# A change to a kernel

A Trainium2 kernel in Tile for eight cores. Each change is traced through the code before it is run; then its result is given, and at the end why.

## The inputs

From the reference program:

~~~python
D_MODEL = 1024
BATCH = 1
SEQ = 1024
DEPTH = 2
N_MIXERS = 2
N_LAYERS_A = (DEPTH + 1) // 2
N_LAYERS_B = DEPTH // 2
D_FF = 4 * D_MODEL
EPS = 1e-6
CHUNK = 128
A_WIDTH = 2 * D_MODEL
A_GROUPS = 8
A_GROUP_DIM = A_WIDTH // A_GROUPS
B_HEADS = 16
B_HEAD_DIM = D_MODEL // B_HEADS
Q_BLOCK = 128
kernel_name = "hybrid_gmlp_stickbreaking_trunk"
_drawn_inputs = setup_float32
def setup_float32(seed: int = 0) -> dict:
    key = jax.random.key(0)
    ks = jax.random.split(key, 16)
    f32 = jnp.float32
    def nrm(k, shape, scale):
        return jax.random.normal(k, shape, f32) * scale
    x = jax.random.normal(ks[0], (BATCH, SEQ, D_MODEL), f32)
    norm_mix_pre = 1.0 + nrm(ks[1], (DEPTH, D_MODEL), 0.02)
    norm_mix_post = 1.0 + nrm(ks[2], (DEPTH, D_MODEL), 0.02)
    norm_ffn_pre = 1.0 + nrm(ks[3], (DEPTH, D_MODEL), 0.02)
    norm_ffn_post = 1.0 + nrm(ks[4], (DEPTH, D_MODEL), 0.02)
    a_w_in = nrm(ks[5], (N_LAYERS_A, D_MODEL, 2 * A_WIDTH), D_MODEL ** -0.5)
    a_v_g = 1.0 + nrm(ks[6], (N_LAYERS_A, A_WIDTH), 0.02)
    a_v_b = nrm(ks[7], (N_LAYERS_A, A_WIDTH), 0.02)
    a_w_s = nrm(ks[8], (N_LAYERS_A, A_GROUPS, CHUNK, CHUNK), CHUNK ** -0.5)
    a_b_s = 1.0 + nrm(ks[9], (N_LAYERS_A, A_GROUPS, CHUNK), 0.01)
    a_w_out = nrm(ks[10], (N_LAYERS_A, A_WIDTH, D_MODEL), A_WIDTH ** -0.5)
    b_w_qkv = nrm(ks[11], (N_LAYERS_B, D_MODEL, 3 * D_MODEL), D_MODEL ** -0.5)
    b_w_out = nrm(ks[12], (N_LAYERS_B, D_MODEL, D_MODEL), D_MODEL ** -0.5)
    mlp_w1 = nrm(ks[13], (DEPTH, D_MODEL, D_FF), D_MODEL ** -0.5)
    mlp_w2 = nrm(ks[14], (DEPTH, D_FF, D_MODEL), D_FF ** -0.5)
    return {"x": x, "norm_mix_pre": norm_mix_pre, "norm_mix_post": norm_mix_post,
            "norm_ffn_pre": norm_ffn_pre, "norm_ffn_post": norm_ffn_post,
            "a_w_in": a_w_in, "a_v_g": a_v_g, "a_v_b": a_v_b, "a_w_s": a_w_s,
            "a_b_s": a_b_s, "a_w_out": a_w_out, "b_w_qkv": b_w_qkv, "b_w_out": b_w_out,
            "mlp_w1": mlp_w1, "mlp_w2": mlp_w2}
def setup_float32(seed=0):
    import zlib
    import numpy as np
    out = dict(_drawn_inputs(seed))
    spreads = {}
    factors = {'norm_mix_post': 2.898,
     'norm_ffn_pre': 3.342,
     'norm_ffn_post': 10.38,
     'a_v_g': 33.901,
     'a_v_b': 33.476,
     'a_b_s': 49.698}
    for name, (base, spread) in spreads.items():
        noise = np.random.default_rng([zlib.crc32(name.encode()), seed]).standard_normal(out[name].shape)
        drawn = base * np.exp(spread * noise) if base else spread * noise
        out[name] = __import__('jax').numpy.asarray(drawn.astype(out[name].dtype))
    for name, factor in factors.items():
        out[name] = (out[name] * factor).astype(out[name].dtype)
    return out
def setup_inputs():
    return {k: jnp.asarray(v).astype(jnp.bfloat16) for k, v in setup_float32(0).items()}
~~~

## The kernel

This version passes the check below.

~~~python
import contextlib
from concourse import bass, mybir
BF = mybir.dt.bfloat16
F32 = mybir.dt.float32
I32 = mybir.dt.int32
ACT = mybir.ActivationFunctionType
ALU = mybir.AluOpType
EPS = 1e-6
GROUP = [list(range(8))]
AXES = ("core_a", "core_b", "hbm")
NP = 4
PT = 256
OT = 32
def input_shard_spec():
    return {
        "a_v_g": (None, AXES),
        "a_v_b": (None, AXES),
        "a_w_s": (None, AXES, None, None),
        "a_b_s": (None, AXES, None),
        "a_w_out": (None, AXES, None),
        "mlp_w1": (None, None, AXES),
        "mlp_w2": (None, AXES, None),
        "b_w_out": (None, AXES, None),
    }
DELTA = {}
class Plan:
    def __init__(self, slots):
        self.tasks = []
        self.filler = None
        self.group = "start"
        self.slots = {k: [0.0] * n for k, n in slots.items()}
    def add(self, eng, dur, fn, deps=(), prio=5.0, acq=(), rel=(), lat=None, tab=None):
        name = fn.__qualname__ if fn is not None else "-"
        name = [n for n in name.split(".") if n not in ("<locals>", "fn", "_body")][-1]
        prio += DELTA.get(self.group, 0.0) + DELTA.get(self.group + "." + name, 0.0)
        t = dict(group=self.group, name=name, eng=eng, dur=dur, fn=fn, deps=[d for d in deps if d is not None], prio=prio, acq=acq, rel=rel,
                 lat=lat, tab=tab, id=len(self.tasks), end=None)
        self.tasks.append(t)
        return t
    def run(self):
        free, todo, order, table, sent = {}, list(self.tasks), [], None, ()
        while todo:
            best = None
            for t in todo:
                ok = True
                ready = 0.0
                for d in t["deps"]:
                    if d["end"] is None:
                        ok = False
                        break
                    lat = d["lat"] if d["lat"] is not None else (0.13 if d["eng"] == t["eng"] else 0.25)
                    ready = max(ready, d["end"] + (0.0 if d["eng"] == t["eng"] == "pe" else lat))
                if not ok:
                    continue
                for r in t["acq"]:
                    if not self.slots[r]:
                        ok = False
                        break
                    ready = max(ready, min(self.slots[r]) + 0.25)
                if not ok:
                    continue
                if t["eng"] == "dma" and t["deps"] and t["deps"][-1] is sent:
                    best = ((), max(ready, free.get("dma", 0.0)), t, "dma", t["dur"])
                    break
                if t["eng"] == "any":
                    sa, sd = max(ready, free.get("act", 0.0)), max(ready, free.get("dve", 0.0))
                    eng, dur = ("act", sc(t["dur"])) if sa + sc(t["dur"]) <= sd + ve(t["dur"]) else ("dve", ve(t["dur"]))
                else:
                    eng, dur = t["eng"], t["dur"] and t["dur"] + (1.3 if t["tab"] and t["tab"] != table else 0.0)
                est = max(ready, free.get(eng, 0.0))
                if dur is None:
                    dur = max(0.4, free.get("dma", 0.0) - est) + 0.35
                key = (int(est * 10 + 0.5), t["prio"], t["id"])
                if best is None or key < best[0]:
                    best = (key, est, t, eng, dur)
            _, est, t, eng, dur = best
            sent = t if t["dur"] is None else None
            if t["eng"] == "any":
                t["any"] = eng
            t["eng"], t["dur"] = eng, dur
            table = t["tab"] or table
            for r in t["acq"]:
                self.slots[r].remove(min(self.slots[r]))
            t["end"] = est + t["dur"]
            free[t["eng"]] = t["end"]
            for r in t["rel"]:
                self.slots[r].append(t["end"])
            todo.remove(t)
            order.append((est, t["id"], t))
        self.length = max(t["end"] for t in self.tasks)
        last = 2.5
        for t in sorted((t for t in self.tasks if t["eng"] == "pe"), key=lambda t: t["end"]):
            gap = t["end"] - t["dur"] - last
            if gap > 0.7 and t["group"] != "fin3":
                n = int(0.5 * (gap - 0.2) / 0.066)
                order.append((t["end"] - t["dur"] - 0.01, -1, dict(fn=lambda n=n: self.filler(n))))
            last = t["end"]
        for _, _, t in sorted(order, key=lambda o: (o[0], o[1])):
            if "any" in t:
                t["fn"](t["any"])
            elif t["fn"] is not None:
                t["fn"]()
def pe(cols):
    return cols / 1950.0 + 0.01
def sc(n):
    return 0.06 + n * 0.00083
def ve(n, rate=1.0):
    return 0.065 + n * 0.00104 * rate
def kernel(tc, ins, outs):
    nc = tc.nc
    out = outs[0]
    with contextlib.ExitStack() as es:
        es.enter_context(tc.manual_schedule())
        _body(tc, nc, ins, out, es)
def _body(tc, nc, ins, out, es):
    const = es.enter_context(tc.sbuf_pool(name="const", bufs=1))
    wp = es.enter_context(tc.sbuf_pool(name="wp", bufs=1))
    act = es.enter_context(tc.sbuf_pool(name="act", bufs=1))
    sm = es.enter_context(tc.sbuf_pool(name="sm", bufs=4))
    ps = es.enter_context(tc.psum_pool(name="ps", bufs=1))
    xin = []
    def load_x(c):
        t = act.tile([128, 1024], BF, name="xin", tag="xin", bufs=9)
        nc.sync.dma_start(out=t[:], in_=ins["x"][0, 128 * c:128 * c + 128, :])
        xin.append(t)
    load_x(0)
    load_x(1)
    pid = nc.partition_id()
    w_in = ins["a_w_in"][0].rearrange("(k p) n -> p k n", p=128)
    wv = wp.tile([128, 8, 256], BF, name="wv")
    nc.sync.dma_start(out=wv[:], in_=w_in[:, :, bass.ds(pid * 256 + 2048, 256)])
    gn = const.tile([64, 128], BF, name="gn")
    for n, key in enumerate(("norm_mix_pre", "norm_ffn_pre", "norm_mix_post", "norm_ffn_post")):
        nc.scalar.dma_start(out=gn[16 * n:16 * n + 16, :], in_=ins[key].rearrange("i (b p) -> (i b) p", p=128))
    load_x(2)
    load_x(3)
    for c in range(4, 8):
        load_x(c)
    wu = wp.tile([128, 8, 256], BF, name="wu")
    nc.sync.dma_start(out=wu[:], in_=w_in[:, :, bass.ds(pid * 256, 256)])
    xow = act.tile([128, 1024], BF, name="xow", tag="xin", bufs=9)
    for p in range(NP):
        nc.sync.dma_start(out=xow[OT * p:OT * p + OT, :], in_=ins["x"][0, bass.ds(pid * OT + PT * p, OT), :])
    wsn = const.tile([128, 128], BF, name="wsn")
    nc.sync.dma_start(out=wsn[:], in_=ins["a_w_s"][0, 0])
    vg = const.tile([128, 256], BF, name="vg")
    nc.sync.dma_start(out=vg[:], in_=ins["a_v_g"][0, :].partition_broadcast(128))
    r2l = const.tile([2, 256], BF, name="r2l")
    nc.vector.memset(r2l[:], 1.0)
    nc.sync.dma_start(out=r2l[0:1, :], in_=ins["a_v_b"][0:1, :])
    r2r = const.tile([2, 256], BF, name="r2r")
    for c in range(2):
        nc.sync.dma_start(out=r2r[1:2, 128 * c:128 * c + 128], in_=ins["a_b_s"][0, 0:1, :])
    woa = wp.tile([128, 2, 1024], BF, name="woa")
    nc.sync.dma_start(out=woa[:], in_=ins["a_w_out"][0].rearrange("(k p) n -> p k n", p=128))
    wf = [wp.tile([128, 8192], BF, name=f"wf{i}", tag=f"wf{i}", bufs=1) for i in range(2)]
    w1 = [w[:, 0:4096].rearrange("p (k n) -> p k n", k=8) for w in wf]
    w2 = [w[:, 4096:8192].rearrange("p (k n) -> p k n", k=4) for w in wf]
    wqkv = wp.tile([128, 8, 3, 128], BF, name="wqkv")
    wob = wp.tile([128, 1024], BF, name="wob")
    wq3 = ins["b_w_qkv"][0].rearrange("(k p) n -> p k n", p=128)
    def after(t, src):
        nc.vector.tensor_copy(out=t, in_=src)
    def load_part(dst, dram, src):
        after(dst[0:1, 0, 0:1], src)
        nc.sync.dma_start(out=dst, in_=dram)
    def load_w1(i, half, src):
        sl = slice(4 * half, 4 * half + 4)
        load_part(w1[i][:, sl, :], ins["mlp_w1"][i].rearrange("(k p) n -> p k n", p=128)[:, sl, :], src)
    def load_w2(i, half, src):
        sl = slice(2 * half, 2 * half + 2)
        load_part(w2[i][:, sl, :], ins["mlp_w2"][i].rearrange("(k p) n -> p k n", p=128)[:, sl, :], src)
    def load_qkv(n, src):
        load_part(wqkv[:, :, n, :], wq3[:, :, bass.ds(pid * 128 + 1024 * n, 128)], src)
    def load_wob(src):
        after(wob[0:1, 0:1], src)
        nc.sync.dma_start(out=wob[:], in_=ins["b_w_out"][0])
    ident = const.tile([128, 128], BF, name="ident")
    nc.gpsimd.memset(ident[:], 0.0)
    nc.gpsimd.affine_select(out=ident[:], in_=ident[:], compare_op=ALU.not_equal, fill=1.0, base=0,
                            pattern=[[-1, 128]], channel_multiplier=1)
    tri = const.tile([128, 128], BF, name="tri")
    nc.gpsimd.memset(tri[:], 1.0)
    nc.gpsimd.affine_select(out=tri[:], in_=tri[:], compare_op=ALU.is_ge, fill=0.0, base=0,
                            pattern=[[1, 128]], channel_multiplier=-1)
    negm = const.tile([128, 128], BF, name="negm")
    nc.gpsimd.memset(negm[:], 0.0)
    nc.gpsimd.affine_select(out=negm[:], in_=negm[:], compare_op=ALU.is_gt, fill=-30000.0, base=0,
                            pattern=[[-1, 128]], channel_multiplier=1)
    ones_c = const.tile([128, 1], BF, name="ones_c")
    nc.vector.memset(ones_c[:], 1.0)
    avg = const.tile([128, 1], BF, name="avg")
    nc.vector.memset(avg[:], 1.0 / 1024.0)
    avgs = const.tile([128, 128], BF, name="avgs")
    nc.vector.memset(avgs[:], 1.0 / 1024.0)
    mhalf = const.tile([128, OT], F32, name="mhalf")
    nc.vector.memset(mhalf[:], -0.5)
    ident_f = const.tile([128, 128], F32, name="ident_f")
    nc.vector.tensor_copy(out=ident_f[:], in_=ident[:])
    sel = const.tile([OT, 4, OT], F32, name="sel")
    nc.vector.tensor_copy(out=sel[:], in_=ident_f[0:OT, 0:OT].unsqueeze(1).broadcast_to([OT, 4, OT]))
    epst = const.tile([128, 1], F32, name="epst")
    nc.vector.memset(epst[:], EPS)
    wct = const.tile([128, 128], BF, name="wct")
    zeros = const.tile([128, 1024], BF, name="zeros")
    nc.gpsimd.memset(zeros[:], 0.0)
    gt = const.tile([128, 64], F32, name="gt")
    def gain(n, i, width):
        return gt[:, 16 * n + 8 * i:16 * n + 8 * i + 8].unsqueeze(2).broadcast_to([128, 8, width])
    def mm_tile(shape):
        return ps.tile(shape, F32, name="mm", tag="mm", bufs=3)
    def tr_tile(shape):
        return ps.tile(shape, BF, name="tr", tag="tr", bufs=2)
    def coll(p, dst, src, inc_kw, shared_in=False, part=0):
        with tc.collective(replica_groups=GROUP, shared_outs=[dst], shared_ins=[src] if shared_in else [],
                           sems=1, stream=("p", p, part)) as cc:
            inc = cc.remote_dma_broadcast_einops(dst, src, remote_sem=cc.sems[0], **inc_kw)
            cc.wait_inc(cc.sems[0], inc, acquire=[dst], acquire_for_writing=[src] if shared_in else [])
    misc = ps.tile([128, 512], F32, name="misc", tag="misc", bufs=1)
    turn = dict(st=0, po=0)
    def st_tile():
        turn["st"] = (turn["st"] + 1) % 4
        return misc[:, 256 + OT * turn["st"]:256 + OT * turn["st"] + OT]
    def po_tile():
        turn["po"] = 1 - turn["po"]
        return misc[:, 128 * turn["po"]:128 * turn["po"] + 128]
    plan = Plan(dict(mm=3, tr=2, pz=2, po=2, st=4, att=4, snd=3, hg=5, uT=4, gT=2, hid=2, rl=2, oT=2, h0=4, xs=2, vT=2, xr=2))
    add = plan.add
    def filler(n):
        for _ in range(n):
            nc.tensor.matmul(misc[:, 384:512], lhsT=ident[:], rhs=ident[:], start=True, stop=True)
    plan.filler = filler
    V = {}
    def load(us, fn, deps=()):
        return add("dma", us, fn, deps, lat=2.5)
    dx = [load(0.8, None) for _ in range(2)]
    dwv = load(1.7, None)
    dgn = load(0.2, None)
    dx += [load(0.8, None) for _ in range(6)]
    dwu = load(1.7, None)
    dxow = load(0.8, None)
    dsp = load(0.6, None)
    dwoa = load(1.7, None)
    h0 = [act.tile([128, 8, PT], BF, name="h0", tag="h0", bufs=4) for _ in range(NP)]
    def gains_fn():
        pg = tr_tile([128, 64])
        nc.tensor.transpose(pg[:], gn[:], ident[0:64, 0:64])
        nc.vector.tensor_copy(out=gt[:], in_=pg[:])
    tg = add("pe", 0.2, gains_fn, [dgn], prio=0, acq=["tr"], rel=["tr"], lat=0.5)
    th0 = []
    tv, tst = [], []
    def sq0(p, c):
        def fn():
            if c == 0:
                V["ss", p] = sm.tile([128, 2], F32, name="ss0", tag="ss0")
            junk = act.tile([128, 1024], BF, name="junk", bufs=2)
            nc.scalar.activation(out=junk[:], in_=xin[2 * p + c][:], func=ACT.Square, accum_out=V["ss", p][:, c:c + 1])
        return fn
    def pow0(p, c):
        def fn():
            t = sm.tile([128, 1], F32, name="t0", tag="t0")
            nc.gpsimd.tensor_scalar(out=t[:], in0=V["ss", p][:, c:c + 1], scalar1=1.0 / 1024, scalar2=EPS, op0=ALU.mult, op1=ALU.add)
            V["r0", p, c] = sm.tile([128, 1], F32, name="r0", tag="r0")
            nc.gpsimd.tensor_tensor(out=V["r0", p, c][:], in0=t[:], in1=mhalf[:, 0:1], op=ALU.pow)
        return fn
    def scale0(p, c):
        def fn():
            V["xs", p, c] = act.tile([128, 1024], BF, name="xs", bufs=2)
            nc.vector.tensor_scalar(out=V["xs", p, c][:], in0=xin[2 * p + c][:], scalar1=V["r0", p, c][:], scalar2=None, op0=ALU.mult)
        return fn
    def trans0(p, c):
        def fn():
            V["pt", p, c] = tr_tile([128, 8, 128])
            for k in range(8):
                nc.tensor.transpose(V["pt", p, c][:, k, :], V["xs", p, c][:, 128 * k:128 * k + 128], ident[:])
        return fn
    def evac0(p, c):
        def fn():
            for b in ((0, 4), (4, 8)) if p == 0 else ((0, 8),):
                nc.vector.tensor_tensor(out=h0[p][:, b[0]:b[1], 128 * c:128 * c + 128], in0=V["pt", p, c][:, b[0]:b[1], :],
                                        in1=gain(0, 0, 128)[:, b[0]:b[1], :], op=ALU.mult)
        return fn
    def vmm(p, c):
        def fn():
            pv = V["pv", p, c] = mm_tile([128, 256])
            for k in range(8):
                nc.tensor.matmul(pv[:], lhsT=h0[p][:, k, 128 * c:128 * c + 128], rhs=wv[:, k, :], start=(k == 0), stop=(k == 7))
        return fn
    def vgelu(p, c):
        def fn():
            V["vf", p, c] = act.tile([128, 256], F32, name="vf", tag="vf", bufs=8)
            nc.scalar.activation(out=V["vf", p, c][:], in_=V["pv", p, c][:], func=ACT.Gelu)
        return fn
    def vstat(p, c):
        def fn():
            if c == 0:
                V["st", p] = sm.tile([128, 2, 6], F32, name="bst", tag="bst")
            nc.vector.bn_stats(out=V["st", p][:, c, :], in_=V["vf", p, c][:])
        return fn
    def stat_coll(p):
        def fn():
            V["sr", p] = act.tile([128, 2, 8, 6], F32, name="sr", tag="sr", bufs=4)
            coll(p, V["sr", p][:], V["st", p][:], dict(repeat="R p c s -> S p c R s"))
        return fn
    def umm(p, b):
        def fn():
            if b == 0:
                V["pu", p] = mm_tile([128, 2, PT])
            for k in range(8):
                nc.tensor.matmul(V["pu", p][:, b, :], lhsT=wu[:, k, 128 * b:128 * b + 128], rhs=h0[p][:, k, :], start=(k == 0), stop=(k == 7))
        return fn
    def ugelu(p):
        def fn():
            V["uT", p] = act.tile([128, 2, PT], BF, name="uT", bufs=4)
            nc.scalar.activation(out=V["uT", p][:], in_=V["pu", p][:], func=ACT.Gelu)
        return fn
    tug = []
    for p in range(NP):
        plan.group = f"v{p}"
        s = [add("act", 0.95, sq0(p, 0), [dx[2 * p]], prio=1)]
        s.append(add("act", 0.95, sq0(p, 1), [dx[2 * p + 1], s[0]], prio=1))
        r = [add("pool", 0.7, pow0(p, c), [s[c]], prio=1) for c in range(2)]
        ev = []
        for c in range(2):
            t = add("dve", ve(1024, 0.26), scale0(p, c), [r[c]], prio=1, acq=["xs"])
            t = add("pe", 0.6, trans0(p, c), [t, tg], prio=1, acq=["tr"], rel=["xs"])
            t = add("dve", ve(1024), evac0(p, c), [t, tg], prio=1, rel=["tr"])
            ev.append(t)
        th0.append(ev)
        vs = []
        for c in range(2):
            t = add("pe", pe(2048), vmm(p, c), [ev[c], dwv], prio=2 + 0.1 * p, acq=["mm"])
            t = add("act", sc(256), vgelu(p, c), [t], prio=0.5, rel=["mm"], tab="gelu")
            vs.append(add("dve", ve(256), vstat(p, c), [t] + vs, prio=0.5))
        t = add("pool", None, stat_coll(p), vs, prio=1, lat=0.37)
        tst.append(add("dma", 0.2, None, [t], prio=0, lat=0.8))
        plan.group = f"u{p}"
        t1 = add("pe", pe(2048), umm(p, 0), ev + [dwu], prio=2.15 + 0.1 * p, acq=["mm"])
        t2 = add("pe", pe(2048), umm(p, 1), [t1], prio=2.15 + 0.1 * p)
        tug.append(add("act", sc(512), ugelu(p), [t2], prio=1, rel=["mm"], tab="gelu"))
    xT = [act.tile([128, 8, OT], F32, name=f"xT{p}") for p in range(NP)]
    def resid_pe():
        V["ptx"] = tr_tile([128, 8, 128])
        for k in range(8):
            nc.tensor.transpose(V["ptx"][:, k, :], xow[:, 128 * k:128 * k + 128], ident[:])
    def resid_cp():
        for p in range(NP):
            nc.vector.tensor_copy(out=xT[p][:], in_=V["ptx"][:, :, OT * p:OT * p + OT])
    plan.group = "resid"
    t = add("pe", 0.6, resid_pe, [dxow], prio=2.12, acq=["tr"])
    tres = add("dve", 1.4, resid_cp, [t], prio=2.12, rel=["tr"])
    def sp_trans():
        V["pw"] = tr_tile([128, 128])
        nc.tensor.transpose(V["pw"][:], wsn[:], ident[:])
    def sp_mask():
        nc.vector.tensor_tensor(out=wct[:], in0=V["pw"][:], in1=tri[:], op=ALU.mult)
    def sp_sum():
        V["prs"] = ps.tile([128, 128], F32, name="prs", tag="pz", bufs=2)
        nc.tensor.matmul(V["prs"][0:1, :], lhsT=ones_c[:], rhs=wct[:], start=True, stop=True)
    def sp_row():
        nc.vector.tensor_copy(out=r2r[0:1, :].rearrange("o (c t) -> o c t", c=2), in_=V["prs"][0:1, :].unsqueeze(1).broadcast_to([1, 2, 128]))
    t = add("pe", 0.12, sp_trans, [dsp], prio=2.06, acq=["tr"])
    t = add("dve", 0.2, sp_mask, [t], prio=1.5, rel=["tr"])
    t = add("pe", 0.12, sp_sum, [t], prio=2.0, acq=["pz"])
    tsp = add("dve", 0.33, sp_row, [t], prio=1.5, rel=["pz"])
    dw = {}
    def V_m(key, p):
        return lambda: V["m", key, p][0:1, 0, 0:1]
    sr00 = lambda p: V["sr", p][0:1, 0, 0, 0:1]
    dw["w1", 0] = [load(1.6, lambda h=h: load_w1(0, h, sr00(h)), [tst[h]]) for h in range(2)]
    dw["w2", 0] = [load(1.6, lambda h=h: load_w2(0, h, sr00(2 + h)), [tst[2 + h]]) for h in range(2)]
    def project(p, key, nk, lhs, rhs, deps, prio, cut=False):
        def pmm(j):
            def fn():
                pm = V["pm", p, j] = mm_tile([128, 2, PT])
                for b in range(2):
                    for k in range(nk):
                        nc.tensor.matmul(pm[:, b, :], lhsT=lhs(k, 2 * j + b), rhs=rhs(k), start=(k == 0), stop=(k == nk - 1))
            return fn
        def evac(j):
            def fn(eng):
                if ("snd", key, p) not in V:
                    V["snd", p] = V["snd", key, p] = act.tile([128, 8, 8, OT], BF, name="snd", tag="snd", bufs=3)
                src = V["pm", p, j][:].rearrange("p b (s t) -> p s b t", s=8)
                cp = nc.scalar.copy if eng == "act" else nc.vector.tensor_copy
                cp(out=V["snd", p][:, :, 2 * j:2 * j + 2, :], in_=src)
            return fn
        def red(b0, b1):
            def fn():
                if b0 == 0:
                    V["m", key, p] = act.tile([128, 8, OT], BF, name="rs", tag="rs", bufs=4)
                coll(p, V["m", key, p][:, b0:b1].rearrange("p b t -> p (b t)"), V["snd", p][:, :, b0:b1].rearrange("p s b t -> p s (b t)"),
                     dict(reduce="R p S f -> S p f", op=ALU.add), shared_in=True, part=b0)
            return fn
        plan.group = f"proj{key}{p}"
        ev, first, arr = [], [], []
        for j in range(4):
            t = add("pe", pe(2 * nk * PT), pmm(j), deps + first, prio=prio, acq=["mm", "snd"] if j == 0 else ["mm"])
            first = first or [t]
            ev.append(add("any", 512, evac(j), [t], prio=prio - 0.5,
                          rel=["mm"]))
            if j == 3 or (cut and j == 1):
                t = add("pool", None, red(0 if j == 1 or not cut else 4, 2 * j + 2), ev[0:2] if j == 1 else ev[2:4] if cut else ev, prio=0, lat=0.37)
                arr.append(add("dma", 1.46 if cut else 2.91, None, [t], prio=0, rel=["snd"] if j == 3 else [], lat=0.75))
        return arr[-1], ev[-1]
    def bc(r):
        return r.unsqueeze(1).broadcast_to([128, 8, OT])
    def mean_sq(p, src, dep, prio, wide=False):
        def sqf():
            V["sq", p] = sm.tile([128, 8, OT], BF, name="sq", tag="sq")
            nc.scalar.activation(out=V["sq", p][:], in_=src()[:], func=ACT.Square)
        def ones():
            pq = V["pq", p] = st_tile()
            for b in range(8):
                nc.tensor.matmul(pq[0:OT, 0:1], lhsT=V["sq", p][:, b, :], rhs=avg[:], start=(b == 0), stop=(b == 7))
        def ones_wide():
            pq = V["pq", p] = st_tile()
            for b in range(8):
                nc.tensor.matmul(pq, lhsT=avgs[:], rhs=V["sq", p][:, b, :], start=(b == 0), stop=(b == 7))
        t = add("act", sc(256) + 0.03, sqf, [dep], prio=prio)
        return add("pe", 0.29, ones_wide if wide else ones, [t], prio=prio, acq=["st"])
    def rsqrt(p, src, dep, scaled=None):
        def eps():
            V["t", p] = sm.tile([128, 1], F32, name="tp", tag="tp")
            bias = V[scaled, "eps"] if scaled else epst
            nc.scalar.activation(out=V["t", p][0:OT, :], in_=V["pq", p][0:OT, 0:1], func=ACT.Identity, bias=bias[0:OT, 0:1])
        def power():
            V["rp", p] = sm.tile([128, 1], F32, name="rp", tag="rp")
            nc.gpsimd.tensor_tensor(out=V["rp", p][0:OT, :], in0=V["t", p][0:OT, :], in1=mhalf[0:OT, 0:1], op=ALU.pow)
        t = mean_sq(p, src, dep, 0)
        t = add("act", 0.15, eps, [t, V[scaled, "task"] if scaled else None], prio=0, rel=["st"])
        return add("pool", 0.55, power, [t], prio=0)
    def rms(p, src, dep, scaled=None):
        def spread():
            pr = st_tile()
            nc.tensor.matmul(pr, lhsT=V["rp", p][0:OT, :].broadcast_to([OT, 128]), rhs=ident_f[0:OT, 0:OT], start=True, stop=True)
            V["r", p] = pr
        t = rsqrt(p, src, dep, scaled)
        return add("pe", 0.28, spread, [t], prio=0, acq=["st"])
    def root(p, src, dep, scaled=None):
        def eps_add():
            V["te", p] = sm.tile([128, OT], F32, name="te", tag="te")
            nc.vector.tensor_tensor(out=V["te", p][:], in0=V["pq", p], in1=V[scaled, "eps"][:], op=ALU.add)
        def sqrt():
            V["t", p] = sm.tile([128, OT], F32, name="rr", tag="rr")
            if scaled:
                nc.scalar.activation(out=V["t", p][:], in_=V["te", p][:], func=ACT.Sqrt)
            else:
                nc.scalar.activation(out=V["t", p][:], in_=V["pq", p], func=ACT.Sqrt, bias=epst[:])
        def recip():
            V["r", p] = sm.tile([128, OT], F32, name="ri", tag="ri")
            nc.vector.reciprocal(out=V["r", p][:], in_=V["t", p][:])
        t = mean_sq(p, src, dep, 0, wide=True)
        if scaled:
            t = add("dve", 0.12, eps_add, [t, V[scaled, "task"]], prio=0, rel=["st"])
        t = add("act", 0.2, sqrt, [t], prio=0, rel=[] if scaled else ["st"], tab="sqrt")
        return add("dve", 0.13, recip, [t], prio=0)
    def post(p, key, n, i, arr, scaled=None):
        def gm():
            V["t1", p] = sm.tile([128, 8, OT], F32, name="t1", tag="t1")
            nc.vector.tensor_tensor(out=V["t1", p][:], in0=V["m", key, p][:], in1=gain(n, i, OT), op=ALU.mult)
        def nm():
            V["t2", p] = sm.tile([128, 8, OT], F32, name="t2", tag="t2")
            nc.vector.tensor_tensor(out=V["t2", p][:], in0=V["t1", p][:], in1=bc(V["r", p]), op=ALU.mult)
        def upd():
            nc.vector.tensor_tensor(out=xT[p][:], in0=xT[p][:], in1=V["t2", p][:], op=ALU.add)
        plan.group = f"post{n}{i}{p}"
        r = (rms if i else root)(p, lambda: V["m", key, p], arr, scaled)
        t1 = add("dve", ve(256), gm, [arr], prio=0.1)
        t = add("dve", ve(256), nm, [t1, r], prio=0, rel=["st"] if i else [])
        return add("dve", ve(256), upd, [t, tres], prio=0)
    def gather(p, key, t):
        def fn():
            hg = V["hg", key, p] = act.tile([128, 8, 8, OT], BF, name="hg", tag="hg", bufs=5)
            coll(p, hg[:].rearrange("p r b t -> p r (b t)"), V["h", p][:].rearrange("p b t -> p (b t)"), dict(repeat="R p f -> S p R f"))
        t = add("pool", None, fn, [t], prio=0, acq=["hg"], lat=0.37)
        return add("dma", 1.46, None, [t], prio=0, lat=0.75)
    def pre(p, i, dep):
        def gx():
            V["t3", p] = sm.tile([128, 8, OT], F32, name="t3", tag="t1")
            nc.vector.tensor_tensor(out=V["t3", p][:], in0=xT[p][:], in1=gain(0, i, OT), op=ALU.mult)
        def nx():
            V["h", p] = sm.tile([128, 8, OT], BF, name="hs", tag="hs")
            nc.vector.tensor_tensor(out=V["h", p][:], in0=V["t3", p][:], in1=bc(V["r", p]), op=ALU.mult)
        plan.group = f"pre{p}"
        r = rms(p, lambda: xT[p], dep)
        t1 = add("dve", ve(256), gx, [dep], prio=0.1)
        t = add("dve", ve(256), nx, [t1, r], prio=0, rel=["st"])
        return gather(p, "m", t)
    def pre_ffn(p, i, dep):
        key = ("f", i, p)
        def gx():
            V["h", p] = sm.tile([128, 8, OT], BF, name="hs", tag="hs")
            nc.vector.tensor_tensor(out=V["h", p][:], in0=xT[p][:], in1=gain(1, i, OT), op=ALU.mult)
        m, n = (OT, 1) if i else (128, OT)
        def factor():
            t = sm.tile([128, OT], F32, name="fe", tag="fe")
            nc.vector.tensor_scalar(out=t[0:m, 0:n], in0=V["pq", p][0:m, 0:n], scalar1=EPS, scalar2=None, op0=ALU.add)
            V[key, "eps"] = sm.tile([128, OT], F32, name="fr", tag="fr", bufs=6)
            nc.vector.scalar_tensor_tensor(out=V[key, "eps"][0:m, 0:n], in0=t[0:m, 0:n], scalar=EPS, in1=t[0:m, 0:n],
                                           op0=ALU.mult, op1=ALU.mult)
        plan.group = f"preffn{i}{p}"
        t = add("dve", ve(256), gx, [dep], prio=0)
        t = gather(p, ("f", i), t)
        r = mean_sq(p, lambda: xT[p], dep, 0.2, wide=i == 0)
        V[key, "task"] = add("dve", 0.3, factor, [r], prio=0.2, rel=["st"])
        V["x", p] = dep
        return t
    mv = sm.tile([128, 8, 2], F32, name="mv", bufs=1)
    tv = sm.tile([128, 8], F32, name="tv", bufs=1)
    rv = sm.tile([128, 8], F32, name="rv", bufs=1)
    def aggr(p):
        def fn():
            for c in range(2):
                nc.vector.bn_aggr(out=mv[:, 2 * p + c, :], in_=V["sr", p][:, c].rearrange("p r s -> p (r s)"))
            nc.vector.tensor_scalar(out=tv[:, 2 * p:2 * p + 2], in0=mv[:, 2 * p:2 * p + 2, 1], scalar1=EPS, scalar2=None, op0=ALU.add)
        return fn
    def rvpow(p):
        def fn():
            nc.gpsimd.tensor_tensor(out=rv[:, 2 * p:2 * p + 2], in0=tv[:, 2 * p:2 * p + 2], in1=mhalf[:, 0:2], op=ALU.pow)
        return fn
    def vnorm(p, c):
        def fn():
            i = 2 * p + c
            V["wcs", i] = sm.tile([128, 128], BF, name="wcs", tag="wcs")
            nc.vector.tensor_scalar(out=V["wcs", i][:], in0=wct[:], scalar1=rv[:, i:i + 1], scalar2=None, op0=ALU.mult)
            V["vn", i] = sm.tile([128, 256], BF, name="vn", tag="vn")
            nc.vector.scalar_tensor_tensor(out=V["vn", i][:], in0=V["vf", p, c][:], scalar=mv[:, i, 0:1], in1=vg[:], op0=ALU.subtract, op1=ALU.mult)
        return fn
    def mix(p):
        def fn():
            pm = V["mix", p] = mm_tile([128, 2, PT])
            for b in range(2):
                nc.tensor.matmul(pm[:, b, :], lhsT=r2l[:, 128 * b:128 * b + 128], rhs=r2r[:], start=True, stop=False)
                for c in range(2):
                    nc.tensor.matmul(pm[:, b, 128 * c:128 * c + 128], lhsT=V["vn", 2 * p + c][:, 128 * b:128 * b + 128],
                                     rhs=V["wcs", 2 * p + c][:], start=False, stop=c == 1)
        return fn
    def gate(p):
        def fn():
            V["gT", p] = act.tile([128, 2, PT], BF, name="gT", bufs=2)
            nc.vector.tensor_tensor(out=V["gT", p][:], in0=V["mix", p][:], in1=V["uT", p][:], op=ALU.mult)
        return fn
    thg = {}
    for p in range(NP):
        plan.group = f"mix{p}"
        t = add("dve", 0.4, aggr(p), [tst[p]], prio=0.9 + 0.1 * p)
        t = add("pool", 0.7, rvpow(p), [t], prio=0)
        vn = [add("dve", 0.6, vnorm(p, c), [t, tsp], prio=0.9 + 0.1 * p) for c in range(2)]
        t = add("pe", 0.75, mix(p), vn + [tug[p]], prio=1.5 + 0.1 * p, acq=["mm"])
        t = add("dve", ve(512), gate(p), [t, tug[p]], prio=0.9 + 0.1 * p, rel=["mm"])
        arr, _ = project(p, "a", 2, lambda k, b: woa[:, k, 128 * b:128 * b + 128], lambda k, p=p: V["gT", p][:, k, :], [t, dwoa], 1.5 + 0.1 * p)
        ma = V_m("a", p)
        if p < 3:
            dw["qkv"] = dw.get("qkv", []) + [load(0.8, lambda n=p, ma=ma: load_qkv(n, ma()), [arr])]
        else:
            dw["wob"] = [load(0.8, lambda ma=ma: load_wob(ma()), [arr])]
        t = post(p, "a", 2, 0, arr)
        thg[p] = pre_ffn(p, 0, t)
    def ffn(p, i, tin, prio):
        def hmm(j, b):
            def fn():
                hg = V["hg", ("f", i), p]
                if b == 0:
                    V["ph", p, j] = mm_tile([128, 2, PT])
                f = 128 * (2 * j + b)
                for k in range(8):
                    nc.tensor.matmul(V["ph", p, j][:, b, :], lhsT=w1[i][:, k, f:f + 128], rhs=hg[:, :, k, :], start=(k == 0), stop=(k == 7))
            return fn
        def relu(j):
            def fn():
                V["rl", p, j] = act.tile([128, 2, PT], BF, name="rl", bufs=2)
                nc.scalar.activation(out=V["rl", p, j][:], in_=V["ph", p, j][:], func=ACT.Relu)
            return fn
        def sqr(j):
            def fn():
                if ("hid", i, p) not in V:
                    V["hid", p] = V["hid", i, p] = act.tile([128, 4, PT], BF, name="hid", bufs=2)
                rl = V["rl", p, j]
                nc.vector.tensor_tensor(out=V["hid", p][:, 2 * j:2 * j + 2, :], in0=rl[:], in1=rl[:], op=ALU.mult)
            return fn
        plan.group = f"ffn{i}{p}"
        sq, first = [], []
        for j in range(2):
            t = add("pe", pe(2048), hmm(j, 0), [tin] + first + dw["w1", i], prio=prio, acq=["mm", "hid"] if j == 0 else ["mm"])
            first = [t]
            t = add("pe", pe(2048), hmm(j, 1), [t], prio=prio, rel=["hg"] if j == 1 else [])
            t = add("act", sc(512), relu(j), [t], prio=prio, acq=["rl"], rel=["mm"])
            sq.append(add("dve", ve(512, 0.52), sqr(j), [t], prio=prio, rel=["rl"]))
        arr, _ = project(p, ("f", i), 4, lambda k, b: w2[i][:, k, 128 * b:128 * b + 128], lambda k: V["hid", p][:, k, :],
                         sq + dw["w2", i], prio, cut=p == 3 and i == 1)
        plan.tasks[arr["id"]]["rel"] = arr["rel"] + ["hid"]
        return arr
    for p in range(NP):
        arr = ffn(p, 0, thg[p], 3 + 0.1 * p)
        mf = V_m(("f", 0), p)
        fn, key = (load_w1, "w1") if p < 2 else (load_w2, "w2")
        dw[key, 1] = dw.get((key, 1), []) + [load(1.6, lambda fn=fn, h=p % 2, mf=mf: fn(1, h, mf()), [arr])]
        t = post(p, ("f", 0), 3, 0, arr, scaled=("f", 0, p))
        thg[p] = pre(p, 1, t)
    kT = act.tile([128, 1024], BF, name="kT")
    vN = act.tile([128, 8, 128], BF, name="vN")
    qT = act.tile([128, 2, 1024], BF, name="qT")
    nc.gpsimd.memset(qT[64:128, 0], 0.0)
    nc.gpsimd.memset(qT[0:64, 1], 0.0)
    def qkv(p, tin):
        def qkmm(n):
            def fn():
                if n == 0:
                    V["qk", p] = mm_tile([128, 2, PT])
                for k in range(8):
                    nc.tensor.matmul(V["qk", p][:, n, :], lhsT=wqkv[:, k, n, :], rhs=V["hg", "m", p][:, :, k, :], start=(k == 0), stop=(k == 7))
            return fn
        def qcp(h):
            def fn(eng):
                hp = slice(64 * h, 64 * h + 64)
                (nc.scalar.copy if eng == "act" else nc.vector.tensor_copy)(out=qT[hp, h, PT * p:PT * p + PT], in_=V["qk", p][hp, 0, :])
            return fn
        def kcp(eng):
            (nc.scalar.copy if eng == "act" else nc.vector.tensor_copy)(out=kT[:, PT * p:PT * p + PT], in_=V["qk", p][:, 1, :])
        def vmm():
            V["vv", p] = mm_tile([128, PT])
            for k in range(8):
                nc.tensor.matmul(V["vv", p][:], lhsT=wqkv[:, k, 2, :], rhs=V["hg", "m", p][:, :, k, :], start=(k == 0), stop=(k == 7))
        def vcp(eng):
            V["vT", p] = act.tile([128, PT], BF, name="vT", bufs=2)
            (nc.scalar.copy if eng == "act" else nc.vector.tensor_copy)(out=V["vT", p][:], in_=V["vv", p][:])
        def vtr():
            V["ptv", p] = tr_tile([128, 2, 128])
            for c in range(2):
                nc.tensor.transpose(V["ptv", p][:, c, :], V["vT", p][:, 128 * c:128 * c + 128], ident[:])
        def vtc(eng):
            (nc.scalar.copy if eng == "act" else nc.vector.tensor_copy)(out=vN[:, 2 * p:2 * p + 2, :], in_=V["ptv", p][:])
        plan.group = f"qkv{p}"
        pr = 1.0 + 0.1 * p
        t = add("pe", pe(2048), qkmm(0), [tin] + dw["qkv"], prio=pr, acq=["mm"])
        t = add("pe", pe(2048), qkmm(1), [t], prio=pr)
        q = add("any", 256, qcp(0), [t], prio=pr)
        q = add("any", 256, qcp(1), [t, q], prio=pr)
        k = add("any", 256, kcp, [t, q], prio=pr, rel=["mm"])
        t = add("pe", pe(2048), vmm, [tin] + dw["qkv"], prio=pr + 0.01, acq=["mm"], rel=["hg"])
        t = add("any", 256, vcp, [t], prio=pr, acq=["vT"], rel=["mm"])
        t = add("pe", 0.15, vtr, [t], prio=pr, acq=["tr"], rel=["vT"])
        return [q, k], add("any", 256, vtc, [t], prio=pr, rel=["tr"])
    def attend(c, h, qk, pr):
        L = 128 * (c + 1)
        hp = slice(64 * h, 64 * h + 64)
        def scores(n0, n1):
            def fn():
                last = n1 == L
                if n0 == 0:
                    V["kp", c, h] = act.tile([128, 1024], F32, name="kp", tag="h0", bufs=4)
                    V["be", c, h] = act.tile([128, 1024], BF, name="be", tag="xin", bufs=9)
                pz = V["pz", c, h, n0] = ps.tile([128, 512], F32, name="pz", tag="pz", bufs=2)
                nc.tensor.matmul(pz[:, 0:n1 - n0], lhsT=qT[:, h, 128 * c:128 * c + 128], rhs=kT[:, n0:n1], start=True, stop=not last)
                if last:
                    nc.tensor.matmul(pz[:, L - 128 - n0:L - n0], lhsT=ident[:], rhs=negm[:], start=False, stop=True)
            return fn
        def sig(n0, n1):
            def fn():
                pz = V["pz", c, h, n0]
                nc.scalar.activation(out=V["kp", c, h][:, n0:n1], in_=pz[:, 0:n1 - n0], func=ACT.Sigmoid, scale=-0.125)
            return fn
        def sigb(n0, n1):
            def fn():
                nc.scalar.activation(out=V["be", c, h][:, n0:n1], in_=V["pz", c, h, n0][:, 0:n1 - n0], func=ACT.Sigmoid, scale=0.125)
            return fn
        def scan(n0, n1):
            def fn():
                if n1 == L:
                    V["P", c, h] = act.tile([128, 1028], BF, name="P", bufs=3)
                    nc.vector.memset(V["P", c, h][:, L:L + 1], 1.0)
                P, kp = V["P", c, h], V["kp", c, h]
                nc.vector.tensor_tensor_scan(out=P[:, n0:n1][:, ::-1], data0=kp[:, n0:n1][:, ::-1], data1=zeros[:, 0:n1 - n0],
                                             initial=1.0 if n1 == L else P[:, n1:n1 + 1], op0=ALU.mult, op1=ALU.add)
            return fn
        def amul():
            A = V["A", c, h] = act.tile([128, 1024], BF, name="A", tag="xin", bufs=9)
            nc.vector.tensor_tensor(out=A[:, 0:L], in0=V["be", c, h][:, 0:L], in1=V["P", c, h][:, 1:L + 1], op=ALU.mult)
        def atr():
            pt = V["pta", c, h] = tr_tile([128, 8, 128])
            for s in range(c + 1):
                nc.tensor.transpose(pt[:, s, :], V["A", c, h][:, 128 * s:128 * s + 128], ident[:])
        def acp(eng):
            AT = V["AT", c, h] = act.tile([128, 8, 128], BF, name="AT", tag="xin", bufs=9)
            (nc.scalar.copy if eng == "act" else nc.vector.tensor_copy)(out=AT[:, 0:c + 1, :], in_=V["pta", c, h][:, 0:c + 1, :])
        plan.group = f"att{c}"
        sg, sb, first = [], [], None
        for n0 in range(0, L, 512):
            n1 = min(n0 + 512, L)
            t = add("pe", pe(n1 - n0 + (128 if n1 == L else 0)), scores(n0, n1), qk + [first, chain[-1]], prio=pr,
                    acq=(["pz", "att", "po"] if h == 0 else ["pz", "att"]) if n0 == 0 else ["pz"])
            first = first or t
            if n0 == 0:
                chain.append(t)
            sg.append(add("act", sc(n1 - n0), sig(n0, n1), [t], prio=pr, tab="sig"))
            sb.append(add("act", sc(n1 - n0), sigb(n0, n1), [t, sg[-1]], prio=pr, rel=["pz"], tab="sig"))
        t = None
        for n0 in reversed(range(0, L, 512)):
            n1 = min(n0 + 512, L)
            t = add("dve", ve(n1 - n0, 2.0), scan(n0, n1), [sg[n0 // 512], t], prio=pr)
        t = add("dve", ve(L, 0.52), amul, [t] + sb, prio=pr - 0.5)
        t = add("pe", 0.07 * (c + 1), atr, [t], prio=pr - 0.5, acq=["tr"])
        t = add("any", L, acp, [t], prio=pr - 0.5, rel=["tr"])
        return t
    def av(c):
        def fn():
            po = V["po", c] = po_tile()
            for s in range(c + 1):
                for h in range(2):
                    hp = slice(64 * h, 64 * h + 64)
                    nc.tensor.matmul(po[hp, :], lhsT=vN[:, s, hp], rhs=V["AT", c, h][:, s, :], start=(s == 0), stop=(s == c))
        return fn
    def ocopy(p, c):
        def fn(eng):
            if c % 2 == 0:
                V["oT", p] = act.tile([128, PT], BF, name="oT", bufs=2)
            (nc.scalar.copy if eng == "act" else nc.vector.tensor_copy)(out=V["oT", p][:, 128 * (c % 2):128 * (c % 2) + 128], in_=V["po", c])
        return fn
    qks, tvs, chain = [], [], [None]
    for p in range(NP):
        a, b = qkv(p, thg[p])
        qks += a
        tvs.append(b)
        oc = []
        pr = 1.05 + 0.1 * p
        for c in (2 * p, 2 * p + 1):
            t = [attend(c, h, list(qks), pr + 0.01 * h) for h in range(2)]
            plan.group = f"att{c}"
            t = add("pe", 0.13 + 0.066 * (c + 1), av(c), t + tvs, prio=pr - 0.5, rel=["att", "att"])
            oc.append(add("any", 128, ocopy(p, c), [t] + oc, prio=0.5, rel=["po"], acq=["oT"] if c % 2 == 0 else []))
        arr, ev = project(p, "b", 1, lambda k, b: wob[:, 128 * b:128 * b + 128], lambda k, p=p: V["oT", p][:], oc + dw["wob"], 0.6)
        plan.tasks[ev["id"]]["rel"] = ev["rel"] + ["oT"]
        t = post(p, "b", 2, 1, arr)
        thg[p] = pre_ffn(p, 1, t)
    def finish(p, arr):
        def order():
            V["xr", p] = sm.tile([128, 2, 2, 128], BF, name="xr", tag="xr", bufs=2)
            x = xT[p][:].rearrange("p (q j) t -> p q j t", j=2)
            hi, lo = (V["xr", p][:, n].rearrange("p j (q t) -> p q j t", t=OT) for n in range(2))
            nc.gpsimd.tensor_copy(out=hi, in_=x)
            nc.gpsimd.tensor_tensor(out=lo, in0=x, in1=hi, op=ALU.subtract)
        def rtr():
            V["pf", p] = ps.tile([128, 2, 2, 128], F32, name="pf", tag="pz", bufs=2)
            for j in range(2):
                for n in range(2):
                    nc.tensor.matmul(V["pf", p][:, 0, j, :], lhsT=V["xr", p][:, n, j], rhs=ident[:], start=(n == 0), stop=(n == 1))
        def gm():
            V["g", p] = sm.tile([128, 2, 128], BF, name="hs", tag="hs")
            nc.vector.tensor_tensor(out=V["g", p][:].rearrange("p j (q t) -> p q j t", t=OT),
                                    in0=V["m", ("f", 1), p][:].rearrange("p (q j) t -> p q j t", j=2),
                                    in1=gain(3, 1, OT).rearrange("p (q j) t -> p q j t", j=2), op=ALU.mult)
        def gmt():
            for j in range(2):
                nc.tensor.matmul(V["pf", p][:, 1, j, :], lhsT=V["g", p][:, j], rhs=ident[:],
                                 start=True, stop=True)
        def res():
            V["fr", p] = sm.tile([128, 256], F32, name="frs", tag="frs")
            nc.scalar.copy(out=V["fr", p][:].rearrange("p (j f) -> p j f", j=2), in_=V["pf", p][:, 0])
        def spread4():
            V["r", p] = st_tile()
            nc.tensor.matmul(V["r", p][:, 0:1], lhsT=sel[:].rearrange("k q t -> k (q t)"), rhs=V["rp", p][0:OT, :], start=True, stop=True)
        cut = ((0, 1), (1, 2)) if p == 3 else ((0, 2),)
        def upd(j):
            def fn():
                if j[0] == 0:
                    V["fo", p] = act.tile([128, 2, 128], BF, name="fo", bufs=2)
                sl = slice(*j)
                nc.vector.scalar_tensor_tensor(out=V["fo", p][:, sl], in0=V["pf", p][:, 1, sl], scalar=V["r", p][:, 0:1],
                                               in1=V["fr", p][:].rearrange("p (j f) -> p j f", j=2)[:, sl], op0=ALU.mult, op1=ALU.add)
            return fn
        def gather(j):
            def fn():
                sl = slice(*j)
                if "xg" not in V:
                    V["xg"] = wp.tile([128, 8, 1024], BF, name="xg", tag="wf0", bufs=1)
                xg = V["xg", p, j] = V["xg"][:, 2 * p + j[0]:2 * p + j[1]].rearrange("p j (r f) -> p (j r f)", f=128).rearrange(
                    "p (r j f) -> p r j f", r=8, f=128)
                coll(p, xg.rearrange("p r j f -> p r (j f)"), V["fo", p][:, sl].rearrange("p j f -> p (j f)"), dict(repeat="R p f -> S p R f"), part=j[0])
            return fn
        def store(j):
            def fn():
                o = out[0, PT * p:PT * p + PT, :].rearrange("(r t) (q j f) -> q t r j f", t=OT, q=4, j=2)
                for q in range(4):
                    (nc.scalar if p == 3 and q % 2 else nc.sync).dma_start(out=o[q, :, :, j[0]:j[1]], in_=V["xg", p, j][OT * q:OT * q + OT])
            return fn
        plan.group = f"fin{p}"
        tr = add("pool", 1.0, order, [V["x", p]], prio=4 + 0.1 * p, acq=["xr"])
        tr = add("pe", 0.3, rtr, [tr], prio=4 + 0.1 * p, acq=["pz"])
        tr = add("act", sc(256), res, [tr], prio=1, rel=["xr"])
        t1 = add("dve", ve(256), gm, [arr], prio=0.1)
        t1 = add("pe", 0.16, gmt, [t1, tr], prio=0)
        r = rsqrt(p, lambda: V["m", ("f", 1), p], arr, ("f", 1, p))
        r = add("pe", 0.1, spread4, [r], prio=0, acq=["st"])
        t = r
        for j in cut:
            w = (j[1] - j[0]) / 2
            t = add("dve", ve(256 * w), upd(j), [t1, r, t], prio=0, rel=["pz", "st"] if j[1] == 2 else [])
            g = add("pool", None, gather(j), [t], prio=0, lat=0.37)
            g = add("dma", 1.46 * w, None, [g], prio=0, lat=0.75)
            add("dma", 1.6 * w, store(j), [g], prio=0, lat=2.0)
    for p in range(NP):
        finish(p, ffn(p, 1, thg[p], 3 + 0.1 * p))
    plan.run()
    print("planned", plan.length)
~~~

## The check

Each version is built for the chip and then run in the instruction-level simulator with its race detector on. The run must end, and the outputs must be finite and agree with the reference within bounds. A version can fail by a data race, a semaphore race, a deadlock, NaN or inf, wrong values, a read of memory that it has not written, or a refusal by the build. The simulator fills memory that was never written with NaN and refuses most reads of bytes that still belong to an earlier tile. Tile gives a tile its slot at its first write; tiles of one tag take their slots in the order in which the code first writes them, while other ready work may be reordered; a deadlock over slots is found when the kernel is built.

## Change 1, to the kernel above

~~~diff
--- before.py
+++ after.py
@@ -22,7 +22,17 @@
         "mlp_w2": (None, AXES, None),
         "b_w_out": (None, AXES, None),
     }
-DELTA = {}
+DELTA = {
+    "att0": 2.67, "att2": -16.58, "att4": -3.91, "att5": -2.71, "att6": 2.1, "att6.acp": 5.28, "att6.scores": -4.56,
+    "att7": -5.56, "ffn01": -1.81, "ffn03": 12.02, "ffn10": -0.44, "ffn11": 2.05, "ffn12.sqr": -0.89, "ffn13": -1.36,
+    "fin0": 2.44, "fin0.eps": 1.23, "fin0.ones": 3.34, "fin1.rtr": 2.42, "fin2.ones": -0.63, "mix2": 2.2,
+    "post200": 4.23, "post210": -13.7, "post211": -9.16, "post213": 2.91, "post301": 6.02, "post303": -18.54,
+    "pre1.spread": 2.52, "preffn02": 5.64, "preffn02.ones_wide": -2, "preffn10.gx": -5.48, "preffn11.factor": -1.63,
+    "preffn12.sqf": -0.89, "preffn13": 3.04, "proj('f', 0)1": 2, "proj('f', 0)3": 1.26, "proj('f', 0)3.evac": -0.84,
+    "proj('f', 1)0.pmm": 0.23, "proj('f', 1)3": -3.78, "projb0": -1.05, "projb1": -2.24, "projb2": -8.73,
+    "qkv0": 20.46, "qkv1": 22.52, "qkv1.vmm": -0.87, "qkv2": 0.79, "qkv3": 1.72, "qkv3.vtr": 0.17, "resid": -0.49,
+    "u0": -6.74, "u2": 24.52, "u3": 20.16, "v1": 8.27, "v2": 14.43, "v2.scale0": -0.18, "v3": 3.42,
+}
 class Plan:
     def __init__(self, slots):
         self.tasks = []
@@ -224,7 +234,7 @@
     def po_tile():
         turn["po"] = 1 - turn["po"]
         return misc[:, 128 * turn["po"]:128 * turn["po"] + 128]
-    plan = Plan(dict(mm=3, tr=2, pz=2, po=2, st=4, att=4, snd=3, hg=5, uT=4, gT=2, hid=2, rl=2, oT=2, h0=4, xs=2, vT=2, xr=2))
+    plan = Plan(dict(mm=3, tr=2, pz=2, po=2, st=4, att=4, P=3, snd=3, hg=5, uT=4, gT=2, hid=2, rl=2, oT=2, h0=4, xs=2, vT=2, xr=2))
     add = plan.add
     def filler(n):
         for _ in range(n):
@@ -663,7 +673,8 @@
             return fn
         def sigb(n0, n1):
             def fn():
-                nc.scalar.activation(out=V["be", c, h][:, n0:n1], in_=V["pz", c, h, n0][:, 0:n1 - n0], func=ACT.Sigmoid, scale=0.125)
+                nc.gpsimd.tensor_scalar(out=V["be", c, h][:, n0:n1], in0=V["kp", c, h][:, n0:n1], scalar1=-1.0, scalar2=1.0,
+                                        op0=ALU.mult, op1=ALU.add)
             return fn
         def scan(n0, n1):
             def fn():
@@ -693,13 +704,13 @@
             first = first or t
             if n0 == 0:
                 chain.append(t)
-            sg.append(add("act", sc(n1 - n0), sig(n0, n1), [t], prio=pr, tab="sig"))
-            sb.append(add("act", sc(n1 - n0), sigb(n0, n1), [t, sg[-1]], prio=pr, rel=["pz"], tab="sig"))
+            sg.append(add("act", sc(n1 - n0), sig(n0, n1), [t], prio=pr, rel=["pz"], tab="sig"))
+            sb.append(add("pool", 0.07 + (n1 - n0) / 1400, sigb(n0, n1), [sg[-1]], prio=pr))
         t = None
         for n0 in reversed(range(0, L, 512)):
             n1 = min(n0 + 512, L)
-            t = add("dve", ve(n1 - n0, 2.0), scan(n0, n1), [sg[n0 // 512], t], prio=pr)
-        t = add("dve", ve(L, 0.52), amul, [t] + sb, prio=pr - 0.5)
+            t = add("dve", ve(n1 - n0, 2.0), scan(n0, n1), [sg[n0 // 512], t], prio=pr, acq=["P"] if n1 == L else [])
+        t = add("dve", ve(L, 0.52), amul, [t] + sb, prio=pr - 0.5, rel=["P"])
         t = add("pe", 0.07 * (c + 1), atr, [t], prio=pr - 0.5, acq=["tr"])
         t = add("any", L, acp, [t], prio=pr - 0.5, rel=["tr"])
         return t
~~~

### Trace

1. Hunks in order.
 - `DELTA` gains priority offsets keyed by group or group.name. It touches emission order only.
 - `Plan(...)` gains a slot class `P=3`.
 - `sigb` becomes a `nc.gpsimd.tensor_scalar` reading `kp` (SBUF, tag `h0`) and writing `be` (tag `xin`). It no longer reads `pz`.
 - The `sig` task now carries `rel=["pz"]`. The `sigb` task moves to engine "pool" with dep `[sg[-1]]`.
 - The first scan acquires `P` and `amul` releases it.

2. Value of the new `sigb`. `kp = sigmoid(-z/8)` comes from `scale=-0.125`, and the new line computes `kp * -1.0 + 1.0`, which is sigmoid(z/8), the old `be`. For a masked column z is about -30000, so kp is 1 and be is 0, as before. For z/8 = -10 the true value is 4.5e-5 and the fp32 cancellation error near 1 is about 6e-8, below the bf16 rounding of `be`. Values agree.

3. Legality. Both operands are SBUF tiles: `V["kp", c, h] = act.tile([128, 1024], F32 ...)` and `V["be", c, h] = act.tile([128, 1024], BF ...)`. The Trainium skill's PSUM page bars GpSimd from PSUM, and the moved instruction has dropped its `pz` operand. `pow0` already issues `nc.gpsimd.tensor_scalar` with two immediates on fp32, and `order` casts fp32 to bf16 on the same engine. Shapes are both [128, n1-n0]. Legal.

4. Does every byte of `kp` and `be` have a writer before its reader? For c=0, L=128: `sig(0,128)` writes kp[0:128], `sigb` reads the same slice, and `amul` reads be[0:128]. For c=4, L=640: the chunks are (0,512) and (512,640), each with its own sig and sigb. For c=7 they are (0,512) and (512,1024). `amul` depends on `[t] + sb`, so all chunks are emitted first, and Tile supplies the waits from ACT to Pool and from Pool to DVE. Nothing unwritten is read.

5. Early release of `pz`. The readers of a `pz` tile are now only `sig`, since `sigb` no longer names `V["pz", ...]`. Two slots rotate: scores writes, sig reads, and the slot is free. The next `scores` or `pf` tile waits on the sig read through Tile. Releasing at sig is exact.

6. Can `kp` be overwritten while Pool still reads it? Tag `h0` has four buffers. `att=4` is acquired at the first scores and released by `av`, which depends on atr, amul and thus `sb`. At most four kp tiles are live in emission order, and the Pool read is always emitted before the release. The original four h0 tiles must be finished by `umm(3)`. `u2` gets +24.52 and `u3` +20.16, so could they be emitted after attention? The key is `(int(est * 10 + 0.5), t["prio"], t["id"])`: time comes first, so a bad priority loses only while PE has other work ready at the same tenth. Beyond that, `mix(p)` depends on `tug[p]`. The first kp tiles need the whole first layer of p=0, with several collectives, during which PE is idle at times. No printed line forces u3 ahead of att, yet the time key makes the opposite order implausible.

7. Tag `xin`, nine buffers, now with `be` first written on Pool. Per attention unit the lives are be with A (through amul), A until `atr`, then AT from `acp` until `av`. That is at most two at a time, and four units give eight of nine. The nine original tiles (eight xin and xow) are last read by `scale0` and `resid_pe`, and `resid` has only -0.49. Moving `be` to a later first write shortens its life. The count holds.

8. Slot class `P`. `P` tiles have `bufs=3`, first written by the memset in the scan with `n1 == L`. That is the first scan added, since the loop is `reversed`. For L=128 the single scan has n1 == L; for L=1024 the (512,1024) scan acquires and the (0,512) scan does not. `amul` releases once. Balanced: 16 acquisitions and 16 releases. A holder of P waits for further scans on DVE and for `sb` on Pool, neither of which acquires P. Hence no cycle, and emission now respects the three buffers.

9. Would Pool ordering add a hang? Pool also carries `coll` calls, `power`, `rvpow` and `order`. A sigb emitted behind a collective waits for it, and its own dependency is an ACT sig emitted earlier. Every core builds the same plan, since pid enters only through addresses, so all cores have the same Pool order. Each wait points to something earlier in the common order, and no cycle is seen. Contention with VectorE over the shared port costs only time.

10. Could the planner itself run dry, leaving `best` as None? The acquisitions hold in a tree: hmm takes mm and hid, and relu and sqr return mm and rl; project takes mm and snd, and the arrival returns snd and hid. Scores take att, po and pz, and `chain` fixes their order so c is never split against c+1. `rtr` may hold both `pz` for fin0 and fin1, starving scores; these come back after ffn1 of p=0 and p=1, which need no `pz`. Priorities are unlikely to create a new cycle of this kind.

11. Slots counted but rotated: `st_tile` cycles `turn["st"]` modulo 4 while the plan counts only free ones. Suppose A holds region 0, B, C and D take 1 to 3, and B frees first: the next caller takes region 0 over A. Offsets such as `"preffn02": 5.64` and `"fin0.eps": 1.23` lengthen a hold. Does the printed code exclude four acquisitions during one hold? Nothing does so strictly. A hold ends with one short ACT or DVE instruction, whereas each tile index p uses the class in a serial chain separated by collectives of several µs. `misc` is one tile, so the outcome would be a wrong value, not a race. This remains open but improbable.

12. `po_tile` similarly: two regions, and `ocopy` is chained within p by `oc`. A swap across p would need ocopy(c+1) emitted before ocopy(c), with a fresh `av` also ahead of it. Between them a new scores, scan and transpose chain runs for microseconds, so the copy is out long before.

13. Names keyed by p only, under the new order: `V["sq", p]`, `V["pq", p]` and `V["t", p]` are rewritten by the next stage of the same p. The pre_ffn mean square is off the main chain, but gather, ffn and a reduce stand between it and the next `mean_sq`. `V["snd", p]` and `V["hid", p]` follow that chain itself.

14. `xg` shares tag `wf0` with `bufs=1`, so every layer-0 ffn must be emitted before the first fin gather. `"ffn03": 12.02` lowers that one. Fin0 comes after attention, proj b, gather and a whole second ffn, with idle PE stretches that get fillers, so ffn03 fits long before. The gT, wcs and vn rotations (2, 4 and 4 buffers) need mix(p) and proj a(p) to keep pace. `u0` at -6.74 and the unshifted mix0 and mix1 help there.

15. Weighing. The new Pool instruction is equivalent, legal and ordered; the `pz` and `P` bookkeeping matches the readers. The riskiest new access is Pool reading `kp` after `pz` is released, and it is closed by `amul`'s dependency `[t] + sb` ahead of the `att` release at `av`. The remaining exposure is the reordering from `DELTA`: a slot deadlock first, then an overwritten `st` region. Neither follows from the printed lines. A pass is forecast.

Verdict before the run: it passes the check (chance of passing: 82 in 100).

### Result

The version passed the check.

## Why change 1 passed

A near version deadlocked:

~~~text
concourse.bass_interp.DeadlockException: Deadlock detected!
Tile P_1840 (needed by I-1841, InstMemset from kernel.py::683) is waiting for a slot of tag 'P' (without tag= or offset=, a tile's tag is its name) of pool 'act' (bufs=3); all of that tag's slots are held by P_1782, P_1797, P_1811.
If the tiles on a line above must be live at the same time, raise bufs= for their tag or give some of them another tag.
Core 0, ins I-1842, InstTensorScalarPtr from kernel.py::685 deadlocked waiting for instruction I-1841, InstMemset from kernel.py::683 to start in instruction I-1842
[cut]
~~~

From that version to this one:

~~~diff
--- before.py
+++ after.py
@@ -24,13 +24,13 @@
     }
 DELTA = {
-    "att0.sig": 0.5, "att2": 3.8, "att3": 8.15, "att3.amul": 1.85, "att4.scan": 1.92, "att5": -12.98, "att6": -1.42,
-    "att7": -1.73, "ffn13": -6.13, "fin0": 2.21, "fin1": -2.22, "fin1.spread4": -3.61, "fin2": 4.19,
-    "fin2.ones": -1.98, "mix2": -0.44, "mix3.mix": -1.43, "post200": 8.71, "post211": -9.86, "post212.gm": 0.15,
-    "post303": 0.62, "post303.eps_add": -7.04, "pre3": 5.06, "pre3.gx": -1.45, "preffn01": 5.67, "preffn03": 14.32,
-    "preffn10": 6.39, "preffn10.gx": -3.77, "preffn11.gx": -0.35, "preffn11.ones": 1.23, "proj('f', 0)0.pmm": 0.22,
-    "proj('f', 0)1": 13.26, "proj('f', 1)0": -2.27, "proj('f', 1)2.pmm": -3.79, "proja3": 8.71, "projb1": -20.44,
-    "projb2": -1.66, "projb2.pmm": 1.53, "projb3": -1.28, "qkv0": 9.51, "qkv1": 14.2, "qkv1.kcp": 2.53, "qkv2": 3.25,
-    "qkv3": 4.19, "resid.sp_sum": 1.4, "u0.umm": -0.06, "u2": 29.57, "u3": 8.93, "v1": 3.83, "v2": 6.18, "v3": 0.77,
-    "v3.scale0": 13.42,
+    "att0": 2.67, "att2": -16.58, "att4": -3.91, "att5": -2.71, "att6": 2.1, "att6.acp": 5.28, "att6.scores": -4.56,
+    "att7": -5.56, "ffn01": -1.81, "ffn03": 12.02, "ffn10": -0.44, "ffn11": 2.05, "ffn12.sqr": -0.89, "ffn13": -1.36,
+    "fin0": 2.44, "fin0.eps": 1.23, "fin0.ones": 3.34, "fin1.rtr": 2.42, "fin2.ones": -0.63, "mix2": 2.2,
+    "post200": 4.23, "post210": -13.7, "post211": -9.16, "post213": 2.91, "post301": 6.02, "post303": -18.54,
+    "pre1.spread": 2.52, "preffn02": 5.64, "preffn02.ones_wide": -2, "preffn10.gx": -5.48, "preffn11.factor": -1.63,
+    "preffn12.sqf": -0.89, "preffn13": 3.04, "proj('f', 0)1": 2, "proj('f', 0)3": 1.26, "proj('f', 0)3.evac": -0.84,
+    "proj('f', 1)0.pmm": 0.23, "proj('f', 1)3": -3.78, "projb0": -1.05, "projb1": -2.24, "projb2": -8.73,
+    "qkv0": 20.46, "qkv1": 22.52, "qkv1.vmm": -0.87, "qkv2": 0.79, "qkv3": 1.72, "qkv3.vtr": 0.17, "resid": -0.49,
+    "u0": -6.74, "u2": 24.52, "u3": 20.16, "v1": 8.27, "v2": 14.43, "v2.scale0": -0.18, "v3": 3.42,
 }
 class Plan:
@@ -235,5 +235,5 @@
         turn["po"] = 1 - turn["po"]
         return misc[:, 128 * turn["po"]:128 * turn["po"] + 128]
-    plan = Plan(dict(mm=3, tr=2, pz=2, po=2, st=4, att=4, snd=3, hg=5, uT=4, gT=2, hid=2, rl=2, oT=2, h0=4, xs=2, vT=2, xr=2))
+    plan = Plan(dict(mm=3, tr=2, pz=2, po=2, st=4, att=4, P=3, snd=3, hg=5, uT=4, gT=2, hid=2, rl=2, oT=2, h0=4, xs=2, vT=2, xr=2))
     add = plan.add
     def filler(n):
@@ -710,6 +710,6 @@
         for n0 in reversed(range(0, L, 512)):
             n1 = min(n0 + 512, L)
-            t = add("dve", ve(n1 - n0, 2.0), scan(n0, n1), [sg[n0 // 512], t], prio=pr)
-        t = add("dve", ve(L, 0.52), amul, [t] + sb, prio=pr - 0.5)
+            t = add("dve", ve(n1 - n0, 2.0), scan(n0, n1), [sg[n0 // 512], t], prio=pr, acq=["P"] if n1 == L else [])
+        t = add("dve", ve(L, 0.52), amul, [t] + sb, prio=pr - 0.5, rel=["P"])
         t = add("pe", 0.07 * (c + 1), atr, [t], prio=pr - 0.5, acq=["tr"])
         t = add("any", L, acp, [t], prio=pr - 0.5, rel=["tr"])
~~~

The `P` tag has three buffers (`name="P", bufs=3`), while `att=4` lets four attention units be open at once. Each unit writes its `P` tile first in the memset of the scan with `n1 == L`, and reads it last in `amul`. So a fourth memset emitted ahead of the first `amul` has no slot.

In this version that cannot be emitted. The plan holds `P=3`; the first scan carries `acq=["P"] if n1 == L else []`, and `amul` carries `rel=["P"]`. `run()` skips a task whose class is empty (`if not self.slots[r]`), so at most three `P` tiles lie between memset and `amul` in program order.

The near version had `att=4` but no `P` class, and other `DELTA` values. Its message shows that state: `P_1840`, needed by the memset I-1841, waits while `P_1782`, `P_1797` and `P_1811` hold all three slots. Likely the `amul` that would free one stood behind that memset in the manually ordered DVE stream; the message is cut before the rest of the cycle. Priorities such as `"att3.amul": 1.85` and `"att2": 3.8` can push an `amul` late, but which offset did it is not printed. The new `DELTA` run without the `P` class is not run. The deciding rule, that a tile needs a free slot at its first write, comes from the stated check and the message.

On a chip. No chip run of this version is shown, and a pass in the simulator leaves that open.

The trace in hindsight. The forecast was right. Step 8 decided it: one acquisition at the scan with `n1 == L`, one release at `amul`, 16 of each, and no holder of `P` needing a second one. It says "emission now respects the three buffers", which is what the near version lacked. Step 15 nevertheless named the Pool read of `kp` as the riskiest access, though the near version's failure lay on `P`.

Step 1 is false where it says that `DELTA` "touches emission order only": a changed order also changes which engine `run()` picks for an "any" task and how many fillers it inserts. Step 9's "A sigb emitted behind a collective waits for it" is too strong: `cc.wait_inc` by default executes nothing and holds no engine, so a `sigb` queues only behind the issue of the send, not behind its arrival. Step 11's "separated by collectives" is false within `rms`, which takes `st` in `mean_sq` and again in `spread` with no collective between them.

Step 14 argued the `xg` order from timing, but the code forces it. The layer-1 ffn waits for `dw["w1", 1]` and `dw["w2", 1]`, whose loads wait for the arrivals of all four layer-0 ffns, so the readers of `wf0` come before any fin gather.

Steps 6 and 11, and step 14 on `gT`, `wcs` and `vn`, rested on likely timing. The pass settles those doubts for this emitted order only.

To carry over. When a change reorders emission by priorities in a manually scheduled kernel, check for each rotating tag whose buffers are fewer than the units allowed open that the emitted order keeps no more of its tiles live than it has buffers; a counted class of its own, taken no later than the task that first writes the tile and returned no earlier than its last reader, is one way to ensure it.
